# A change to a kernel

A Trainium2 kernel in raw Bass. Each change is traced through the code before it is run; then its result is given, and at the end why.

## The inputs

From the reference program:

~~~python
D_MODEL = 1024
BATCH = 1
SEQ = 256
DEPTH = 2
CTX_LEN = 256
GRID_W = 64
N_MIXERS = 2
EXPAND = 2
D_INNER = EXPAND * D_MODEL
MLSTM_HEADS = 4
MLSTM_HEAD_DIM = D_INNER // MLSTM_HEADS
CHUNK = 64
CONV_K = 3
FOURIER_GROUPS = 8
FOURIER_GROUP_DIM = D_INNER // FOURIER_GROUPS
N_MLSTM_LAYERS = (DEPTH + 1) // 2
N_FOURIER_LAYERS = DEPTH // 2
LAST_MLSTM = ((DEPTH - 1) // N_MIXERS) * N_MIXERS
EPS = 1e-6
H = MLSTM_HEADS
DH = MLSTM_HEAD_DIM
N_EVEN = (DEPTH + 1) // 2
N_ODD = DEPTH // 2
D_A = D_MODEL // 2
A_CONV = 3
D_B = D_MODEL // 2
POOL_WINDOWS = (2, 4, 8, 16)
POOL_GROUPS = len(POOL_WINDOWS)
POOL_GC = D_B // POOL_GROUPS
EV_IN = 3 * D_A + D_B
EV_MIX = D_A + D_B
D_C = D_MODEL // 2
HEAD_DIM = 64
H_C = D_C // HEAD_DIM
Q_BLOCK = 128
D_D = D_MODEL // 2
D_CONV = 31
OD_IN = 3 * D_C + H_C + 2 * D_D
OD_MIX = D_C + D_D
D_FF = int(math.ceil((8 * D_MODEL / 3) / 256) * 256)
ALPHA = (2.0 * DEPTH) ** 0.25
BETA = (8.0 * DEPTH) ** -0.25
LN_EPS = 1e-5
def setup_inputs(seed=0):
    out = dict(first_inputs(seed))
    for name, value in second_inputs(seed + 1).items():
        if name != "x":
            out[name + "_2"] = value
    return out
def setup_inputs(seed=0):
    import zlib
    import numpy as np
    out = dict(_drawn_inputs(seed))
    spreads = {}
    factors = {'m_conv_b': 2.893,
     'm_b_i': 21.848,
     'od_forget_b_2': 39.488,
     'od_dw_b_2': 8.0,
     'od_cn_g_2': 6.015,
     'od_cn_b_2': 21.749}
    for name, (base, spread) in spreads.items():
        noise = np.random.default_rng([zlib.crc32(name.encode()), seed]).standard_normal(out[name].shape)
        drawn = base * np.exp(spread * noise) if base else spread * noise
        out[name] = __import__('jax').numpy.asarray(drawn.astype(out[name].dtype))
    for name, factor in factors.items():
        out[name] = (out[name] * factor).astype(out[name].dtype)
    return out
~~~

## The kernel

This version passes the check below. Parts that the changes do not touch are left out, as marked.

~~~python
from contextlib import ExitStack
import numpy as np
import concourse.bass as bass
from concourse import mybir
F32 = mybir.dt.float32
F32R = mybir.dt.float32r
ALU = mybir.AluOpType
ACT = mybir.ActivationFunctionType
AX = mybir.AxisListType
P = 128
D = 1024
KD = D // P
SEQ = 256
CTX = 256
TOK = CTX + SEQ
E = 2048
KE = E // P
HEADS = 4
DH = E // HEADS
HC = DH // P
# ... lines 21 to 25 left out
KF = FF // P
HALF = 512
KH = HALF // P
FH = 8
FD = 64
TAPS = 31
# ... lines 32 to 36 left out
RING = 2
DFT_H = GD // 2 + 1
DFT_C = 2 * DFT_H
UNROLL = 4
SLOT = 2048
N_ADA0, N_XM, N_QK, N_OZ, N_ADA1, N_MOUT = 8, 8, 8, 16, 16, 8
N_FIN, N_FOUT, N_EVIN, N_EVOUT = 16, 8, 8, 4
N_FFI, N_FFO, N_ODIN, N_ODOUT = KF, KF // 2, 10, 4
STARTS = {}
# ... lines 46 to 51 left out
    STARTS[_name] = _at
    _at += _n
SLOTS = _at
# ... lines 55 to 82 left out
def since(kind, name):
    total = 0
    for other, (n, centred, split, keep) in NORMS.items():
        if other == name:
            return total
        total += {"mean": centred, "centred": centred * n, "var": 1, "root": 1, "hi": split * n,
                  "split": split * n, "out": keep * n}.get(kind, n)
class Chain:
    def __init__(self, eng, sem):
        self.eng, self.sem, self.base, self.n = eng, sem, 0, 0
    def step(self, ins):
        ins.then_inc(self.sem, 1)
        self.n += 1
    def join(self, back=0):
        self.eng.wait_ge(self.sem, self.base + self.n - back)
    def enter(self, i, per):
        self.start, self.per = self.n, per
        self.base, self.n = i * per + self.start, 0
    def leave(self, rounds):
        assert self.n == self.per, (self.n, self.per)
        self.base, self.n = 0, self.start + rounds * self.per
def program(nc, w_in, x_in, ctx_in, vec_in, vec2_in, cst_in, dft_in, fsel_in, row_in, out):
    with ExitStack() as ctx:
        sems = {}
        def S(name):
            if name not in sems:
                sems[name] = ctx.enter_context(nc.semaphore(name))
            return sems[name]
# ... lines 111 to 113 left out
        ring = sb("ring", (P, RING, SLOT))
# ... lines 115 to 119 left out
        rows = sb("rows", (FH, 8))
        ones_d = sb("ones_d", (P, P))
        ones_h = sb("ones_h", (P, P))
# ... lines 123 to 125 left out
        eps = sb("eps", (P, 2))
        rstd = sb("rstd", (P, TOK))
# ... lines 128 to 173 left out
        g_hi = sc("g_hi", (P, KF, SEQ), F32R)
        g_lo = sc("g_lo", (P, KF, SEQ), F32R)
        sq = sc("sq", (P, KD, SEQ))
        gate = sc("gate", (P, 2, SEQ))
        gated = sc("gated", (P, 4, SEQ))
        vec2 = sc("vec2", (P, VECS2))
        pad_a = sc("pad_a", (P, KH, 32 + SEQ))
# ... lines 181 to 193 left out
        acc31 = sc("acc31", (P, KH, SEQ))
        logit = sc("logit", (P, FH, 2, SEQ))
        probT = sc("probT", (P, 2, 2, SEQ))
        vtok = sc("vtok", (P, 2, HALF))
        frow = sc("frow", (FH, 5, SEQ))
        fsel = sc("fsel", (FH, FH, P))
        stat = sc("stat", (P, 3, 2 * FH))
        second.close()
        ps = ctx.enter_context(nc.psum_tensor("ps", [P, 8, 512], F32))
        def vcol(name, k=0, n=1):
            if name in VEC:
                return vec[:, bass.ds(VEC[name][0] + k, n)]
            return vec2[:, bass.ds(VEC2[name][0] + k, n)]
        def cc(name, a=0, b=None):
            o, n = CST[name]
            return cst[:, o + a:o + (n if b is None else b)]
        ident = cc("ident")
        gate_w = vcol("gate_w", 0, 48 * 16).rearrange("p (c g) -> p c g", g=16)
        forget_w = vcol("forget_w", 0, KD * FH).rearrange("p (k f) -> p k f", f=FH)
        pool_w = vcol("pool_w", 0, KH * P).rearrange("p (g d) -> p g d", d=P)
        wide_tiles = [w[:, :, :].rearrange("p s (k n) -> p s k n", k=8) for w in (w_hi, w_lo)]
        head_tiles = [w[:, :, :].rearrange("p s (k n) -> p s k n", k=4) for w in (w_hi, w_lo)]
        deep_tiles = [w[:, :, :].rearrange("p s (k n) -> p s k n", k=2) for w in (w_hi, w_lo)]
        acc = ps[:, 4:8, :].rearrange("p b n -> p (b n)").rearrange("p (m t) -> p m t", t=SEQ)
        mean_ps = ps[:, 0, 0:SEQ]
        var_ps = ps[:, 1, 0:SEQ]
        def wide(a, n):
            return a.rearrange("p (o t) -> p o t", o=1).to_broadcast([P, n, a.shape[1]])
        loaded = [S(f"weights_loaded_{s}") for s in range(RING)]
        block = ctx.enter_context(nc.Block())
        @block.sync
# ... lines 225 to 238 stand in the diff
                sp.dma_start(out[:, k], X[:, k, :]).then_inc(S("result_stored"), 16)
            sp.wait_ge(S("result_stored"), 32)
        @block.tensor
        def _(pe):
            mm = nc.tensor.matmul
            def slot(q0, body, t, u, i=0):
                for half in range(2):
                    pe.wait_ge(S("lo_ready"), i * (2 * UNROLL) + (2 * (q0 + u) + half + 1))
                    body(t, u % 4, (q0 + u) % 2, half)\
                        .then_inc(S("slot_done") if half else S("half_used"), 1)
            def walk(n, q0, body):
                for t in range(min(n, UNROLL)):
                    slot(q0, body, t, t)
                at = UNROLL
                if n // UNROLL > 2:
                    with pe.Fori(1, n // UNROLL) as i:
                        for u in range(UNROLL):
                            slot(q0, body, i * UNROLL + u, u, i)
                    at = n // UNROLL * UNROLL
                for t in range(at, n):
                    slot(q0, body, t, t)
            def triple(dst, w, x, start, stop):
                (w_h, w_l), (x_h, x_l) = w, x
                mm(dst, w_h, x_h, start=start, stop=False, skip_group_check=True)
                mm(dst, w_h, x_l, start=False, stop=False, skip_group_check=True)
                return mm(dst, w_l, x_h, start=False, stop=stop, skip_group_check=True)
            def project(n, name, x, moved, norm=None, before=0, last_slot=None):
                def body(t, u, s, half):
                    if half == 0 and (not isinstance(t, int) or t >= 4):
                        pe.wait_ge(moved, t + (before - 3))
                    if half == 0 and last_slot is not None and t == n - 1:
                        last_slot()
                    for k in range(4 * half, 4 * half + 4):
                        if norm is not None and isinstance(t, int) and t == 0:
                            pe.wait_ge(S("norm_split"), since("split", norm) + k + 1)
                        for b in range(2):
                            last = triple(ps[:, u, b * SEQ:(b + 1) * SEQ],
                                          [w[:, s, k, b * P:(b + 1) * P] for w in wide_tiles],
                                          [a[:, k, :] for a in x], k == 0 and b == 0, k == KD - 1)
                    return last
                walk(n, STARTS[name], body)
            def summing(x, wait, slots):
                def body(t, u, s, half):
                    wait(t * 2 + half, t)
                    for m in range(KD):
                        last = triple(acc[:, m, :], [w[:, s, half, m * P:(m + 1) * P] for w in deep_tiles],
                                      [a[:, t * 2 + half, :] for a in x],
                                      isinstance(t, int) and t == 0 and half == 0 and m % 2 == 0, half == 1)
                        if t == slots - 1 and half == 1 and m in (1, 3, 5):
                            last.then_inc(S("bank_summed"), 1)
                    return last
                return body
            def accumulate(n, name, x, wait):
                walk(n, STARTS[name], summing(x, wait, n))
            def column_sum(dst, weight, src, n, ready, done, before=0):
                for k in range(n):
                    if ready is not None:
                        pe.wait_ge(ready, before + k + 1)
                    last = mm(dst, weight, src(k), start=(k == 0), stop=(k == n - 1))
                last.then_inc(done, 1)
            pe.wait_ge(S("silc_split"), 1)
            def ada_rows(q, bank):
                def body(t, u, s, half):
                    for k in range(4 * half, 4 * half + 4):
                        for w in wide_tiles:
                            last = mm(ps[0:4, bank, u * SEQ:(u + 1) * SEQ], silc_parts[:, k, :], w[:, s, k, :],
                                      start=(k == 0 and w is wide_tiles[0]),
                                      stop=(k == KD - 1 and w is wide_tiles[1]), skip_group_check=True)
                    return last
                for u in range(2):
                    slot(q, body, u, u)
            def ada_turn(pair, bank, col):
                pe.wait_ge(S("ada_moved"), pair + 1)
# ... lines 312 to 315 left out
            for pair in range(N_ADA0 // 2):
                if pair >= 2:
                    pe.wait_ge(S("ada_moved"), pair - 1)
# ... lines 319 to 328 left out
            def xm_slot(t, u, i):
                for half in range(2):
                    pe.wait_ge(S("lo_ready"), i * 4 + (2 * (STARTS["xm"] + u) + half + 1))
# ... lines 332 to 348 left out
            for hd in range(HEADS):
                for part in range(2):
                    for half in range(2):
                        pe.wait_ge(S("lo_ready"), 2 * (STARTS["qk"] + 2 * hd + part) + half + 1)
# ... lines 353 to 436 left out
            def out_slots(a, z):
                body = summing((y_hi, y_lo), lambda c, t: pe.wait_ge(S("y_ready"), c // HC + 1), N_MOUT)
# ... lines 439 to 450 left out
            for n in range(HEADS):
# ... lines 452 to 454 left out
                pair = N_ADA0 // 2 + 2 * n
# ... lines 456 to 515 left out
            accumulate(N_FOUT, "fout", (g_hi, g_lo), lambda c, t: pe.wait_ge(S("fy_split"), c // 2 + 1))
# ... lines 517 to 524 left out
            accumulate(N_EVOUT, "evout", (g_hi, g_lo), lambda c, t: pe.wait_ge(S("evmix_split"), max(c + 1, KH)))
# ... lines 526 to 532 left out
            def forget():
                pe.wait_ge(S("norm_out"), since("out", "ffn0") + KD)
                for k in range(KD):
                    last = mm(ps[0:FH, 4, 0:SEQ], forget_w[:, k, :], X[:, k, :], start=(k == 0),
                              stop=(k == KD - 1))
                last.then_inc(S("forget_done"), 1)
            def odd_in(t, u, s, half):
                if half == 0 and t >= 4:
                    pe.wait_ge(S("odin_moved"), t - 3)
                if half == 0 and t == 3:
                    forget()
                for k in range(4 * half, 4 * half + 4):
                    if t == 0:
                        pe.wait_ge(S("norm_split"), since("split", "ffn0") + k + 1)
                    for b in range(2):
                        w = [a[:, s, k, b * P:(b + 1) * P] for a in wide_tiles]
                        x = [a[:, k, :] for a in (x_hi, x_lo)]
                        if t >= 8:
                            w, x = [a[:, k, b * P:(b + 1) * P] for a in (x_hi, x_lo)], \
                                [a[:, s, k, :] for a in wide_tiles]
                        last = triple(ps[:, u, b * SEQ:(b + 1) * SEQ], w, x, k == 0 and b == 0, k == KD - 1)
                return last
            walk(N_ODIN, STARTS["odin"], odd_in)
            pe.wait_ge(S("cum_ready"), 1)
# ... lines 557 to 569 stand in the diff
                    mm(ps[:, (hd + 2) % 4, t * SEQ:t * SEQ + n], U[lo:lo + FD, hd // 2, t * P:(t + 1) * P],
                       U[lo:lo + FD, KH + hd // 2, 0:n], start=True, stop=False)
# ... lines 572 to 584 stand in the diff
                    pe.wait_ge(S("probT_moved"), hd - 1)
                b = hd % 2
                nc.tensor.transpose(ps[:, b, 0:P], logit[:, hd, 0, 0:P], ident)
                nc.tensor.transpose(ps[:, b, P:2 * P], logit[:, hd, 1, 0:P], ident)
# ... lines 589 to 594 stand in the diff
                    turn(hd + 1)
# ... lines 596 to 608 stand in the diff
        def _(act):
            do = nc.scalar.activation
            chain = Chain(act, S("act_order"))
            def hi(q, i=0, per=0):
                if isinstance(q, int) and q >= SLOTS:
                    return
                act.wait_ge(loaded[q % RING], i * (16 * per // RING) + (q // RING + 1) * 16)
                for half in range(2):
                    if q >= 2:
                        act.wait_ge(S("slot_done" if half else "half_used"), i * per + (q - 1))
                    part = slice(half * SLOT // 2, (half + 1) * SLOT // 2)
                    do(w_hi[:, q % 2, part], ring[:, q % RING, part], ACT.Copy).then_inc(S("hi_ready"), 1)
            def load_root():
                chain.join()
                chain.step(do(warm[:, :], eps[:, 0:1], ACT.Sqrt))
            def units(n, name, body=None):
                q0 = STARTS[name]
                def unit(t, u, i=0):
                    if body is None and isinstance(t, int) and t == n - 1:
                        load_root()
                    hi(q0 + u + 2, i, UNROLL)
# ... lines 630 to 633 left out
                at = UNROLL
                if n // UNROLL > 2:
# ... lines 636 to 638 left out
                    at = (n // UNROLL - 1) * UNROLL
# ... lines 640 to 647 left out
            do(silc_parts[:, :, 0:2], silc[:, :, :], ACT.Copy).then_inc(S("silc_rounded"), 1)
# ... lines 649 to 655 left out
            act.dma_start(rows[:, :], row_in).then_inc(S("rows_ready"), 16)
            hi(2)
            act.wait_ge(S("ctx_ready"), 16)
            for k in range(KD):
                do(V[:, k, 0:CTX], xconv[:, k, 0:CTX], ACT.Square).then_inc(S("squares_0"), 1)
# ... lines 661 to 663 left out
            do(rstd[:, :], ps[:, 6, :], ACT.Sqrt, bias=eps[:, 0:1]).then_inc(S("root_0"), 1)
            hi(N_ADA0 - 2)
            hi(N_ADA0 - 1)
            for k in range(KD):
                if k in (0, 3):
                    hi(STARTS["xm"] + k // 3)
                for t, col, dst in ((0, 1, hc), (1, 0, hl)):
                    act.wait_ge(S("scaled_0"), 2 * k + t + 1)
                    do(dst[:, 0, k, :], V[:, k, t * CTX:t * CTX + SEQ], ACT.Identity,
                       bias=modl[:, k, col:col + 1]).then_inc(S("h_rounded"), 1)
# ... lines 674 to 678 left out
            def silu(i, u):
                for b in range(2):
                    act.wait_ge(S("conv_done"), i * 4 + (2 * u + b + 1))
                    a = xconv[:, i * 4 + (2 * u + b), :]
                    do(a, a, ACT.Silu).then_inc(S("xconv_ready"), 1)
# ... lines 684 to 691 left out
            def round_head(hd):
                if hd:
                    act.wait_ge(S("slot_done"), STARTS["qk"] + 2 * hd)
                for k in range(HC):
                    act.wait_ge(S("xconv_ready"), HC * hd + k + 1)
                    do(xsplit[:, 0, k, :], xconv[:, HC * hd + k, :], ACT.Copy).then_inc(S("xc_rounded"), 1)
# ... lines 698 to 755 left out
            def weigh(hd):
# ... lines 757 to 765 left out
                for d, t, lo, hi in ((0, 0, 0, SEQ), (0, 1, 0, SEQ), (0, 2, P, SEQ),
                                     (1, 0, 0, SEQ), (1, 1, 0, SEQ), (1, 3, 0, P)):
                    chain.step(do(w[:, d, t, lo:hi], ps[:, 0, d * SEQ + lo:d * SEQ + hi], ACT.Exp,
                                  bias=gcol[:, d, t, hd:hd + 1]))
# ... lines 770 to 778 left out
            def move_values(hd):
# ... lines 780 to 782 left out
                at = 4 if hd < HEADS - 1 else 0
                do(work(2 * (hd % 2)), ps[:, at:at + 2, :].rearrange("p b (c j) -> p (b c) j", c=2), ACT.Copy)\
                    .then_inc(S("heads_moved"), 1)
            def squares(hd):
# ... lines 787 to 790 left out
            def root(hd):
# ... lines 792 to 823 left out
            def norm(name, bias, n=KD, src=X, centred=True, split=True, keep=True):
                for k in range(n):
                    kind = "centred" if centred else "in"
                    act.wait_ge(S(f"norm_{kind}"), since(kind, name) + k + 1)
                    do(sq[:, k, :], src[:, k, :], ACT.Square).then_inc(S("norm_squares"), 1)
                act.wait_ge(S("norm_var"), since("var", name) + 1)
                e = 1 if centred else 0
                do(rstd[:, 0:SEQ], var_ps, ACT.Sqrt, bias=eps[:, e:e + 1]).then_inc(S("norm_root"), 1)
                def shift(dst, k, done):
                    act.wait_ge(S("norm_scaled"), since("scaled", name) + k + 1)
                    if bias is None:
                        do(dst[:, k, :], sq[:, k, :], ACT.Copy).then_inc(done, 1)
                    else:
                        do(dst[:, k, :], sq[:, k, :], ACT.Identity, bias=bias(k)).then_inc(done, 1)
# ... lines 838 to 857 left out
            for t in range(N_FIN):
                hi(STARTS["fin"] + t + 2)
                move_fin(t, t % 4)
                if t == 9:
                    act.wait_ge(S("dft_ready"), 16)
                    do(dft_parts[0], dft[:, :, :], ACT.Copy).then_inc(S("dft_rounded"), 1)
            for g in range(GROUPS):
                if g >= 2:
                    act.wait_ge(S("f_done"), g - 1)
                for n in range(2):
                    act.wait_ge(S("pq_done"), 2 * g + n + 1)
                    do(pq[0][:, g % 2, n, :], ps[:, 2 * (g % 2) + n, 0:DFT_C], ACT.Copy).then_inc(S("pq_rounded"), 1)
# ... lines 870 to 884 left out
            def feed_forward(l):
                def gating(t, u):
# ... lines 887 to 889 left out
                    do(gate[:, u % 2, :], ps[:, u, 0:SEQ], ACT.Silu).then_inc(S("gate_ready"), 1)
                units(N_FFI, f"ffi{l}", gating)
                units(N_FFO, f"ffo{l}")
                norm(f"ffn{l}", lambda k: vcol(f"ffn_b{l}", k), split=l == 0)
            feed_forward(0)
            def move_odin(t, u):
                act.wait_ge(S("slot_done"), STARTS["odin"] + t + 1)
                if t < 4:
                    if t >= 2:
                        act.wait_ge(S("odin_moved"), t - 1)
                    do(gate[:, t % 2, :], ps[:, t, SEQ:2 * SEQ], ACT.Sigmoid).then_inc(S("glu_ready"), 1)
                    return
                if t == 4:
                    act.wait_ge(S("odin_moved"), 4)
                if t < 8:
                    dst = U[:, 2 * (t - 4):2 * (t - 4) + 2, :]
                else:
                    dst = vtok[:, :, (t - 8) * SEQ:(t - 7) * SEQ]
                do(dst, ps[:, u, :].rearrange("p (b j) -> p b j", b=2), ACT.Copy)\
                    .then_inc(S("odin_moved"), 1)
            for t in range(N_ODIN):
                hi(STARTS["odin"] + t + 2)
# ... lines 912 to 923 stand in the diff
                    last = do(a, a, ACT.Exp, scale=FD ** -0.5, bias=stat[:, 1, 2 * hd + t:2 * hd + t + 1],
                              accum_out=stat[:, 2, 2 * hd + t:2 * hd + t + 1])
# ... lines 926 to 940 stand in the diff
                    act.wait_ge(S("attn_done"), hd - 1)
# ... lines 942 to 947 stand in the diff
            norm("mix1", lambda k: vcol("mix_b1", k))
            feed_forward(1)
        @block.gpsimd
        def _(pool):
            pair_op = nc.gpsimd.tensor_tensor
            def lo(q):
                for half in range(2):
                    pool.wait_ge(S("hi_ready"), 2 * q + half + 1)
                    part = slice(half * SLOT // 2, (half + 1) * SLOT // 2)
                    pair_op(w_lo[:, q % 2, part], ring[:, q % RING, part], w_hi[:, q % 2, part],
                        ALU.subtract).then_inc(S("lo_ready"), 1)
            pool.wait_ge(S("lo_ready"), 2 * STARTS["xm"])
            for q in range(STARTS["xm"], STARTS["qk"] + 2):
                lo(q)
            pool.wait_ge(S("slot_done"), STARTS["oz"])
            pool.wait_ge(S("vec_ready"), 16)
            for c in range(KE):
                a = xconv[:, c, CTX:TOK]
                nc.gpsimd.tensor_scalar(a, a, vcol("skip", c), None, ALU.mult).then_inc(S("skip_ready"), 1)
# ... lines 967 to 971 left out
            for t in range(N_OZ // 2):
# ... lines 973 to 976 left out
                for a in (o_sb[:, c, :], xconv[:, c, CTX:TOK]):
                    pair_op(a, a, z_sb[:, c, :], ALU.mult).then_inc(S("z_applied"), 1)
# ... lines 979 to 982 left out
            def rest_of_y(hd):
                pool.wait_ge(S("y_rounded"), hd + 1)
                c = slice(HC * hd, HC * hd + HC)
                pair_op(y_lo[:, c, :], work(2 * (hd % 2)), y_hi[:, c, :], ALU.subtract).then_inc(S("y_ready"), 1)
            pool.wait_ge(S("lo_ready"), 2 * (STARTS["ada1"] + 2))
# ... lines 988 to 994 left out
            for g in range(GROUPS):
                pool.wait_ge(S("fy_rounded"), g + 1)
                c = slice(2 * g, 2 * g + 2)
                pair_op(g_lo[:, c, :], zf[:, c, :], g_hi[:, c, :], ALU.subtract).then_inc(S("fy_split"), 1)
            pool.wait_ge(S("norm_in"), since("in", "rmsf") + KD)
            for a in (pad_a, pad_b, pad_c, pad_d):
                nc.gpsimd.memset(a[:, :, 0:32], 0.0).then_inc(S("pads_clear"), 1)
            for c in range(2 * KH):
                pool.wait_ge(S("evmix_rounded"), c + 1)
                src = U[:, 3 * KH + c if c < KH else c - KH, :]
                pair_op(g_lo[:, c, :], src, g_hi[:, c, :], ALU.subtract).then_inc(S("evmix_split"), 1)
            def feed_forward(l):
                def rest(t, u):
                    pool.wait_ge(S("ffi_rounded"), t + (N_FFI * l + 1))
                    pair_op(g_lo[:, t, :], gated[:, u, :], g_hi[:, t, :], ALU.subtract).then_inc(S("ffi_split"), 1)
                for t in range(4):
                    rest(t, t)
                with pool.Fori(1, N_FFI // 4) as i:
                    for u in range(4):
                        rest(i * 4 + u, u)
                for t in range(N_FFI // 4 * 4, N_FFI):
                    rest(t, t % 4)
# ... lines 1017 to 1029 stand in the diff
            v = nc.vector
            chain = Chain(dve, S("dve_order"))
            def lo(q, i=0, per=0, halves=(0, 1)):
                if isinstance(q, int) and q >= SLOTS:
                    return
                for half in halves:
                    dve.wait_ge(S("hi_ready"), i * (2 * per) + (2 * q + half + 1))
                    part = slice(half * SLOT // 2, (half + 1) * SLOT // 2)
                    v.tensor_tensor(w_lo[:, q % 2, part], ring[:, q % RING, part], w_hi[:, q % 2, part],
                                    ALU.subtract).then_inc(S("lo_ready"), 1)
            def units(n, name, body=None):
                q0 = STARTS[name]
                for t in range(min(n, UNROLL)):
                    lo(q0 + t + 2, halves=() if body is None and t == n - 1 else (0, 1))
                    if body is not None:
                        body(t, t)
                at = UNROLL
                if n // UNROLL > 2:
                    with dve.Fori(1, n // UNROLL - 1) as i:
                        for u in range(UNROLL):
                            lo(q0 + u + 2, i, UNROLL)
                            if body is not None:
                                body(i * UNROLL + u, u)
                    at = (n // UNROLL - 1) * UNROLL
# ... lines 1054 to 1060 left out
            v.memset(ones_h[:, :], 1.0 / HALF).then_inc(S("ones_ready"), 1)
# ... lines 1062 to 1068 left out
            for pair in range(N_ADA0 // 2):
# ... lines 1070 to 1075 left out
                dve.wait_ge(S("slot_done"), 2 * pair + 2)
                if pair >= 2:
                    dve.wait_ge(S("ada_turned"), pair - 1)
                v.tensor_copy(arow[:, pair % 2, :], ps[0:4, 2 + pair % 2, :]).then_inc(S("ada_moved"), 1)
# ... lines 1080 to 1088 left out
            v.scalar_tensor_tensor(scl[:, KD:2 * KD], modl[:, KD:2 * KD, 0], 1.0, vcol("norm_g0", 0, KD),
                                   ALU.add, ALU.mult).then_inc(S("mod0_ready"), 1)
# ... lines 1091 to 1100 left out
            for k in range(KD):
                v.scalar_tensor_tensor(V[:, k, 0:CTX], xconv[:, k, 0:CTX], scl[:, k:k + 1], rstd[:, 0:CTX],
                                       ALU.mult, ALU.mult).then_inc(S("scaled_0"), 1)
                v.scalar_tensor_tensor(V[:, k, CTX:TOK], X[:, k, :], scl[:, KD + k:KD + k + 1],
                                       rstd[:, CTX:TOK], ALU.mult, ALU.mult).then_inc(S("scaled_0"), 1)
# ... lines 1106 to 1134 left out
            def split_head(hd):
                for k in range(HC):
                    dve.wait_ge(S("xc_rounded"), HC * hd + k + 1)
                    v.tensor_tensor(xsplit[:, 1, k, :], xconv[:, HC * hd + k, :], xsplit[:, 0, k, :],
                                    ALU.subtract).then_inc(S("xc_split"), 1)
# ... lines 1140 to 1338 left out
            norm("rms1", lambda k: scl[:, 2 * KD + k:2 * KD + k + 1], False,
                 bias=lambda k: modl[:, 3 * KD + k, 0:1], late=STARTS["fin"] + 1)
# ... lines 1341 to 1351 left out
            def rest_of_pq(g):
                for n in range(2):
                    dve.wait_ge(S("pq_rounded"), 2 * g + n + 1)
                    v.tensor_tensor(pq[1][:, g % 2, n, :], ps[:, 2 * (g % 2) + n, 0:DFT_C], pq[0][:, g % 2, n, :],
                                    ALU.subtract).then_inc(S("pq_moved"), 1)
            rest_of_pq(0)
            for g in range(GROUPS):
# ... lines 1359 to 1365 left out
                v.tensor_copy(g_hi[:, 2 * g:2 * g + 2, :], a).then_inc(S("fy_rounded"), 1)
# ... lines 1367 to 1394 left out
            def taps():
                chain.join()
                for t in range(KH):
                    chain.step(v.tensor_scalar(U[:, t, :], pad_d[:, t, 30:30 + SEQ], vcol("ev_conv", 3 * t), None,
                                               ALU.mult))
                for k in (1, 2):
                    for t in range(KH):
                        chain.join(KH - 1)
                        chain.step(v.scalar_tensor_tensor(U[:, t, :], pad_d[:, t, 30 + k:30 + k + SEQ],
                                                          vcol("ev_conv", 3 * t + k), U[:, t, :],
                                                          ALU.mult, ALU.add))
            def pool_out():
                dve.wait_ge(S("pool_done"), 1)
                for g in range(KH):
# ... lines 1409 to 1412 left out
                    v.tensor_copy(g_hi[:, g, :], U[:, 3 * KH + g, :]).then_inc(S("evmix_rounded"), 1)
# ... lines 1414 to 1438 left out
            for t in range(KH):
                chain.join(KH - 1 - t)
                v.tensor_copy(g_hi[:, KH + t, :], U[:, t, :]).then_inc(S("evmix_rounded"), 1)
# ... lines 1442 to 1445 left out
            def feed_forward(l):
                def gating(t, u):
# ... lines 1448 to 1450 left out
                    v.tensor_tensor(gated[:, u, :], gate[:, u % 2, :], ps[:, u, SEQ:2 * SEQ], ALU.mult)\
                        .then_inc(S("ffi_moved"), 1)
                    dve.wait_ge(S("ffi_moved"), t + (N_FFI * l + 1))
                    v.tensor_copy(g_hi[:, t, :], gated[:, u, :]).then_inc(S("ffi_rounded"), 1)
# ... lines 1455 to 1457 left out
                norm(f"ffn{l}", lambda k: vcol(f"ffn_g{l}", k), True, bias=lambda k: vcol(f"ffn_b{l}", k),
                     split=l == 0, late=STARTS[after[f"ffo{l}"]] + 1)
            feed_forward(0)
            chain.step(v.memset(frow[:, 4, :], 1.0))
            def gated_unit(t):
                dve.wait_ge(S("glu_ready"), t + 1)
                v.tensor_tensor(pad_a[:, t, 32:], gate[:, t % 2, :], ps[:, t, 0:SEQ], ALU.mult)\
                    .then_inc(S("odin_moved"), 1)
            def taps(k, pair):
                for t in pair:
                    chain.join(1)
# ... lines 1469 to 1566 stand in the diff
                 late=STARTS["ffi1"] + 1)
            feed_forward(1)
def _columns(a):
    a = np.asarray(a)
    return np.moveaxis(a.reshape(*a.shape[:-1], -1, P), -1, 0)
def _wide_slots(w, order=None):
    blocks = w.reshape(KD, P, -1, P)
    if order is not None:
        blocks = blocks[:, :, order]
# ... lines 1576 to 1582 left out
def _stream(a):
# ... lines 1584 to 1588 left out
    w_in = _wide_slots(a["m_w_in"][0])
# ... lines 1590 to 1624 left out
    def put(name, value, rows=P):
# ... lines 1626 to 1639 left out
def kernel(**inputs):
# ... lines 1641 to 1643 left out
    rows = np.zeros((FH, 8), np.float32)
# ... lines 1645 to 1658 left out
~~~

## The check

Each version is built for the chip and then run in the instruction-level simulator with its race detector on. The run must end, and the outputs must be finite and agree with the reference within bounds. A version can fail by a data race, a semaphore race, a deadlock, NaN or inf, wrong values, a read of memory that it has not written, or a refusal by the build. The simulator fills memory that was never written with NaN and refuses most reads of bytes that still belong to an earlier tile.

## Change 1, to the kernel above

~~~diff
--- before.py
+++ after.py
@@ -225,14 +225,20 @@
         def _(sp):
             for s in range(RING):
                 sp.dma_start(ring[:, s, :], w_in[s]).then_inc(loaded[s], 16)
-            with sp.Fori(0, SLOTS // RING - 1) as i:
-                for s in range(RING):
-                    sp.wait_ge(S("lo_ready"), i * (2 * RING) + 2 * s + 2)
-                    sp.dma_start(ring[:, s, :], w_in[i * RING + (RING + s)]).then_inc(loaded[s], 16)
-            for s in range(SLOTS % RING):
-                q = SLOTS - 1
+            def load_run(a, z):
+                with sp.Fori(a // RING - 1, z // RING - 1) as i:
+                    for s in range(RING):
+                        sp.wait_ge(S("lo_ready"), i * (2 * RING) + 2 * s + 2)
+                        sp.dma_start(ring[:, s, :], w_in[i * RING + (RING + s)]).then_inc(loaded[s], 16)
+            turned = range(STARTS["odout"] // RING * RING, -(-STARTS["ffi1"] // RING) * RING)
+            load_run(RING, turned.start)
+            for q in turned:
+                at = q
+                if STARTS["odout"] <= q < STARTS["ffi1"]:
+                    at = STARTS["odout"] + (q - STARTS["odout"] + N_ODOUT // 2) % N_ODOUT
                 sp.wait_ge(S("lo_ready"), 2 * (q - RING) + 2)
-                sp.dma_start(ring[:, q % RING, :], w_in[q]).then_inc(loaded[q % RING], 16)
+                sp.dma_start(ring[:, q % RING, :], w_in[at]).then_inc(loaded[q % RING], 16)
+            load_run(turned.stop, SLOTS)
             for half in range(2):
                 k = slice(half * KD // 2, (half + 1) * KD // 2)
                 sp.wait_ge(S("norm_out"), since("out", "ffn1") + (half + 1) * KD // 2)
@@ -557,13 +563,8 @@
             pe.wait_ge(S("fsel_ready"), 16)
             for hd in range(FH):
                 pe.wait_ge(S("odin_moved"), 8 if hd < 2 else N_ODIN)
-                if hd == 4:
-                    column_sum(ps[:, 4, 0:SEQ], ones_h[:, :], lambda k: acc31[:, k, :], KH, S("norm_in"),
-                               S("norm_mean"), since("in", "conv"))
-                    column_sum(ps[:, 5, 0:SEQ], ones_h[:, :], lambda k: sq[:, k, :], KH, S("norm_squares"),
-                               S("norm_var"), since("squares", "conv"))
                 if hd >= 4:
-                    pe.wait_ge(S("logits_moved"), hd - 3)
+                    pe.wait_ge(S("logits_copied"), hd - 3)
                 lo = FD * (hd % 2)
                 for t in range(2):
                     n = P * (t + 1)
@@ -572,13 +573,6 @@
                     last = mm(ps[:, (hd + 2) % 4, t * SEQ:t * SEQ + n], fsel[:, hd, :],
                               frow[:, 3, 0:n], start=False, stop=True)
                 last.then_inc(S("logits_done"), 1)
-            def mixed(c, t):
-                pe.wait_ge(S("conv_split"), min(c, KH - 1) + 1)
-                if c >= KH:
-                    pe.wait_ge(S("attn_split"), c - KH + 1)
-            body = summing((g_hi, g_lo), mixed, N_ODOUT)
-            for t in range(N_ODOUT // 2):
-                slot(STARTS["odout"], body, t, t)
             def turn(hd):
                 pe.wait_ge(S("prob_ready"), hd + 1)
                 if hd >= 2:
@@ -589,6 +583,7 @@
                 nc.tensor.transpose(ps[:, b, 3 * P:4 * P], logit[:, hd, 1, P:2 * P], ident)\
                     .then_inc(S("probT_done"), 1)
             pe.wait_ge(S("logits_moved"), FH)
+            pe.wait_ge(S("logits_copied"), FH)
             turn(0)
             for hd in range(FH):
                 if hd + 1 < FH:
@@ -596,13 +591,34 @@
                 pe.wait_ge(S("probT_moved"), hd + 1)
                 b, lo, c = hd % 2, FD * (hd % 2), hd // 2
                 if c >= 2 and hd % 2 == 0:
-                    pe.wait_ge(S("attn_moved"), c - 1)
+                    pe.wait_ge(S("attn_split"), c - 1)
                 mm(ps[lo:lo + FD, 2 + c % 2, 0:SEQ], vtok[:, 0, hd * FD:(hd + 1) * FD], probT[:, b, 0, :],
                    start=True, stop=False, skip_group_check=True)
                 mm(ps[lo:lo + FD, 2 + c % 2, P:SEQ], vtok[:, 1, hd * FD:(hd + 1) * FD], probT[:, b, 1, P:SEQ],
                    start=False, stop=True, skip_group_check=True).then_inc(S("attn_done"), 1)
-            for t in range(N_ODOUT // 2, N_ODOUT):
+            def mixed_slot(t):
+                def body(t, u, s, half):
+                    c = (KH + 2 * t + half) % (2 * KH)
+                    if c >= KH:
+                        pe.wait_ge(S("attn_split"), c - KH + 1)
+                    else:
+                        pe.wait_ge(S("conv_split"), c + 1)
+                    for m in range(KD):
+                        last = triple(acc[:, m, :], [w[:, s, half, m * P:(m + 1) * P] for w in deep_tiles],
+                                      [a[:, c, :] for a in (g_hi, g_lo)],
+                                      t == 0 and half == 0 and m % 2 == 0, half == 1)
+                        if t == N_ODOUT - 1 and half == 1 and m in (1, 3, 5):
+                            last.then_inc(S("bank_summed"), 1)
+                    return last
                 slot(STARTS["odout"], body, t, t)
+            mixed_slot(0)
+            column_sum(mean_ps, ones_h[:, :], lambda k: acc31[:, k, :], KH, S("norm_in"),
+                       S("norm_mean"), since("in", "conv"))
+            mixed_slot(1)
+            column_sum(var_ps, ones_h[:, :], lambda k: sq[:, k, :], KH, S("norm_squares"),
+                       S("norm_var"), since("squares", "conv"))
+            mixed_slot(2)
+            mixed_slot(3)
             norm("mix1", True)
             feed_forward(1)
         @block.scalar
@@ -912,12 +928,10 @@
                 move_odin(t, t % 4)
                 if t == 4:
                     softplus_of_minus(frow[:, 0, :], frow[:, 1, :], S("forget_moved"), S("forget_log"))
-            for k in range(KH):
-                act.wait_ge(S("norm_centred"), since("centred", "conv") + k + 1)
-                do(sq[:, k, :], acc31[:, k, :], ACT.Square).then_inc(S("norm_squares"), 1)
-            act.wait_ge(S("norm_var"), since("var", "conv") + 1)
-            do(rstd[:, 0:SEQ], ps[:, 5, 0:SEQ], ACT.Sqrt, bias=eps[:, 1:2]).then_inc(S("norm_root"), 1)
-            for hd in range(FH):
+            def copied(hd):
+                act.wait_ge(S("logits_moved"), hd + 1)
+                do(logit[:, hd, 1, 0:P], ps[:, (hd + 2) % 4, 2 * P:3 * P], ACT.Copy).then_inc(S("logits_copied"), 1)
+            def exponentials(hd):
                 act.wait_ge(S("max_ready"), hd + 1)
                 for t in range(2):
                     a = logit[:, hd, t, :]
@@ -926,15 +940,24 @@
                     if t == 0:
                         chain.step(last)
                 last.then_inc(S("exp_ready"), 1)
-                if hd == 1:
-                    for k in range(KH):
-                        act.wait_ge(S("norm_scaled"), since("scaled", "conv") + k + 1)
-                        do(g_hi[:, k, :], acc31[:, k, :], ACT.Silu, bias=vcol("cn_b", k))\
-                            .then_inc(S("conv_hi"), 1)
-                        do(sq[:, k, :], acc31[:, k, :], ACT.Silu, bias=vcol("cn_b", k))\
-                            .then_inc(S("conv_whole"), 1)
-            hi(STARTS["odout"] + 2)
-            hi(STARTS["odout"] + 3)
+            def weighed(hd):
+                act.wait_ge(S("sum_ready"), hd + 1)
+                for t in range(2):
+                    a = logit[:, hd, t, :]
+                    last = do(a, a, ACT.Copy, scale=stat[:, 2, 2 * hd + t:2 * hd + t + 1])
+                    if t == 0:
+                        chain.step(last)
+                last.then_inc(S("prob_ready"), 1)
+            for hd in range(FH + 2):
+                if hd < FH:
+                    copied(hd)
+                if 1 <= hd <= FH:
+                    exponentials(hd - 1)
+                if hd >= 2:
+                    weighed(hd - 2)
+            def round_attention(c):
+                act.wait_ge(S("attn_done"), 2 * c + 2)
+                do(g_hi[:, KH + c, :], ps[:, 2 + c % 2, 0:SEQ], ACT.Copy).then_inc(S("attn_rounded"), 1)
             for hd in range(FH):
                 act.wait_ge(S("probT_done"), hd + 1)
                 if hd >= 2:
@@ -942,6 +965,20 @@
                 chain.step(do(probT[:, hd % 2, 0, :], ps[:, hd % 2, 0:SEQ], ACT.Copy))
                 do(probT[:, hd % 2, 1, P:SEQ], ps[:, hd % 2, 3 * P:4 * P], ACT.Copy)\
                     .then_inc(S("probT_moved"), 1)
+                if hd % 2 and hd >= 3:
+                    round_attention((hd - 3) // 2)
+            round_attention(KH - 1)
+            load_root()
+            hi(STARTS["odout"] + 2)
+            for k in range(KH):
+                act.wait_ge(S("norm_centred"), since("centred", "conv") + k + 1)
+                do(sq[:, k, :], acc31[:, k, :], ACT.Square).then_inc(S("norm_squares"), 1)
+            hi(STARTS["odout"] + 3)
+            act.wait_ge(S("norm_var"), since("var", "conv") + 1)
+            do(rstd[:, 0:SEQ], var_ps, ACT.Sqrt, bias=eps[:, 1:2]).then_inc(S("norm_root"), 1)
+            for k in range(KH):
+                act.wait_ge(S("norm_scaled"), since("scaled", "conv") + k + 1)
+                do(sq[:, k, :], acc31[:, k, :], ACT.Silu, bias=vcol("cn_b", k)).then_inc(S("conv_whole"), 1)
             hi(STARTS["odout"] + 4)
             load_root()
             hi(STARTS["odout"] + 5)
@@ -1017,13 +1054,6 @@
             pool.wait_ge(S("norm_in"), since("in", "mix0") + KD)
             nc.gpsimd.memset(logit[:, :, 0, P:SEQ], NEG).then_inc(S("logit_clear"), 1)
             feed_forward(0)
-            pool.wait_ge(S("lo_ready"), 2 * (STARTS["odin"] + 2))
-            for q in range(STARTS["odin"] + 2, STARTS["odout"] + 2):
-                lo(q)
-            for c in range(KH):
-                pool.wait_ge(S("attn_rounded"), c + 1)
-                pair_op(g_lo[:, KH + c, :], gated[:, c, :], g_hi[:, KH + c, :], ALU.subtract)\
-                    .then_inc(S("attn_split"), 1)
             feed_forward(1)
         @block.vector
         def _(dve):
@@ -1469,98 +1499,106 @@
                     chain.step(v.scalar_tensor_tensor(acc31[:, t, :], pad_a[:, t, bass.ds(k + 2, SEQ)],
                                                       vcol("dw_w", k * KH + t), acc31[:, t, :],
                                                       ALU.mult, ALU.add))
-            def looped_taps(k0, pair):
-                with dve.Fori(0, 2) as i:
-                    chain.enter(i, 2 * 7)
-                    for k in range(7):
-                        taps(i * 7 + (k0 + k), pair)
-                chain.leave(2)
-            for pair in ((0, 1), (2, 3)):
-                for t in pair:
-                    if t < 2:
-                        gated_unit(t)
-                    dve.wait_ge(S("odin_moved"), t + 1)
-                    chain.step(v.tensor_scalar(acc31[:, t, :], pad_a[:, t, 2:2 + SEQ], vcol("dw_w", t),
-                                               vcol("dw_b", t), ALU.mult, ALU.add))
-                looped_taps(1, pair)
-                if pair[0] == 0:
-                    gated_unit(2)
-                    gated_unit(3)
-                    dve.wait_ge(S("forget_done"), 1)
-                    v.tensor_scalar(frow[:, 0, :], ps[0:FH, 4, 0:SEQ], rows[0:FH, 4:5], None, ALU.add)\
-                        .then_inc(S("forget_moved"), 1)
-                looped_taps(15, pair)
-                taps(TAPS - 2, pair)
+            def convolved(k0, k1, pair):
+                for k in range(k0, k1):
+                    taps(k, pair)
+            def first_tap(t):
+                dve.wait_ge(S("odin_moved"), t + 1)
+                chain.step(v.tensor_scalar(acc31[:, t, :], pad_a[:, t, 2:2 + SEQ], vcol("dw_w", t),
+                                           vcol("dw_b", t), ALU.mult, ALU.add))
+            def final_tap(pair):
                 chain.join()
                 for t in pair:
                     v.scalar_tensor_tensor(acc31[:, t, :], pad_a[:, t, TAPS + 1:TAPS + 1 + SEQ],
                                            vcol("dw_w", (TAPS - 1) * KH + t), acc31[:, t, :],
                                            ALU.mult, ALU.add).then_inc(S("norm_in"), 1)
-                if pair[0] == 0:
-                    dve.wait_ge(S("forget_log"), 1)
-                    chain.step(v.scalar_tensor_tensor(frow[:, 0, :], frow[:, 0, :], 0.0, frow[:, 1, :],
-                                                      ALU.min, ALU.subtract))
-                    chain.join()
-                    chain.step(v.tensor_tensor_scan(frow[:, 2, :], frow[:, 4, :], frow[:, 0, :], 0.0,
-                                                    ALU.mult, ALU.add))
-                    chain.join()
-                    v.tensor_scalar(frow[:, 3, :], frow[:, 2, :], -float(FD) ** 0.5, None, ALU.mult)\
-                        .then_inc(S("cum_ready"), 1)
-            dve.wait_ge(S("norm_mean"), since("mean", "conv") + 1)
-            for k in range(KH):
-                v.tensor_tensor(acc31[:, k, :], acc31[:, k, :], ps[:, 4, 0:SEQ], ALU.subtract)\
-                    .then_inc(S("norm_centred"), 1)
-            dve.wait_ge(S("norm_centred"), since("centred", "conv") + KH)
+            for t in (0, 1):
+                lo(STARTS["odin"] + 2 + t)
+                gated_unit(t)
+                first_tap(t)
+            convolved(1, 3, (0, 1))
+            lo(STARTS["odin"] + 4)
+            gated_unit(2)
+            convolved(3, 6, (0, 1))
+            lo(STARTS["odin"] + 5)
+            gated_unit(3)
+            dve.wait_ge(S("forget_done"), 1)
+            v.tensor_scalar(frow[:, 0, :], ps[0:FH, 4, 0:SEQ], rows[0:FH, 4:5], None, ALU.add)\
+                .then_inc(S("forget_moved"), 1)
+            for t in range(6, 10):
+                convolved(4 * t - 18, 4 * t - 14, (0, 1))
+                lo(STARTS["odin"] + t)
+            dve.wait_ge(S("forget_log"), 1)
+            chain.step(v.scalar_tensor_tensor(frow[:, 0, :], frow[:, 0, :], 0.0, frow[:, 1, :],
+                                              ALU.min, ALU.subtract))
+            chain.join()
+            chain.step(v.tensor_tensor_scan(frow[:, 2, :], frow[:, 4, :], frow[:, 0, :], 0.0,
+                                            ALU.mult, ALU.add))
+            chain.join()
+            v.tensor_scalar(frow[:, 3, :], frow[:, 2, :], -float(FD) ** 0.5, None, ALU.mult)\
+                .then_inc(S("cum_ready"), 1)
+            convolved(22, 26, (0, 1))
+            lo(STARTS["odout"])
+            convolved(26, TAPS - 1, (0, 1))
+            final_tap((0, 1))
+            lo(STARTS["odout"] + 1)
+            for t in (2, 3):
+                first_tap(t)
             def masked(hd):
                 dve.wait_ge(S("logits_done"), hd + 1)
                 a = ps[:, (hd + 2) % 4, :]
                 chain.step(v.tensor_tensor(logit[:, hd, 0, 0:P], a[:, 0:P], cc("mask_b"), ALU.add))
-                chain.step(v.tensor_tensor(logit[:, hd, 1, P:SEQ], a[:, 3 * P:4 * P], cc("mask_b"), ALU.add))
-                v.tensor_copy(logit[:, hd, 1, 0:P], a[:, 2 * P:3 * P]).then_inc(S("logits_moved"), 1)
+                v.tensor_tensor(logit[:, hd, 1, P:SEQ], a[:, 3 * P:4 * P], cc("mask_b"), ALU.add)\
+                    .then_inc(S("logits_moved"), 1)
             def maximum(hd):
                 dve.wait_ge(S("logits_moved"), hd + 1)
+                dve.wait_ge(S("logits_copied"), hd + 1)
                 chain.step(v.tensor_reduce(stat[:, 0, 2 * hd:2 * hd + 2], logit[:, hd, :, :], AX.X, ALU.max))
                 chain.join()
                 v.tensor_scalar(stat[:, 1, 2 * hd:2 * hd + 2], stat[:, 0, 2 * hd:2 * hd + 2], -FD ** -0.5, None,
                                 ALU.mult).then_inc(S("max_ready"), 1)
+            def sum_inverse(hd):
+                dve.wait_ge(S("exp_ready"), hd + 1)
+                r = stat[:, 2, 2 * hd:2 * hd + 2]
+                v.reciprocal(r, r).then_inc(S("sum_ready"), 1)
             dve.wait_ge(S("logit_clear"), 1)
-            chain.join()
-            for hd in range(FH):
-                masked(hd)
-                if hd >= 1:
+            for hd in range(FH + 2):
+                if hd < FH:
+                    masked(hd)
+                if 1 <= hd <= FH:
                     chain.join()
                     maximum(hd - 1)
-                if hd == 2:
-                    dve.wait_ge(S("norm_root"), since("root", "conv") + 1)
-                    chain.step(v.reciprocal(rstd[:, 0:SEQ], rstd[:, 0:SEQ]))
-                    chain.join()
-                    for k in range(KH):
-                        v.scalar_tensor_tensor(acc31[:, k, :], acc31[:, k, :], vcol("cn_g", k), rstd[:, 0:SEQ],
-                                               ALU.mult, ALU.mult).then_inc(S("norm_scaled"), 1)
-                if hd == 6:
-                    for k in range(KH):
-                        dve.wait_ge(S("conv_hi"), k + 1)
-                        dve.wait_ge(S("conv_whole"), k + 1)
-                        v.tensor_tensor(g_lo[:, k, :], sq[:, k, :], g_hi[:, k, :], ALU.subtract)\
-                            .then_inc(S("conv_split"), 1)
+                if hd >= 2:
+                    sum_inverse(hd - 2)
+                convolved(1 + hd, 2 + hd, (2, 3))
+            for c in range(KH):
+                convolved(11 + 3 * c, 14 + 3 * c, (2, 3))
+                dve.wait_ge(S("attn_rounded"), c + 1)
+                v.tensor_tensor(g_lo[:, KH + c, :], ps[:, 2 + c % 2, 0:SEQ], g_hi[:, KH + c, :], ALU.subtract)\
+                    .then_inc(S("attn_split"), 1)
+            convolved(23, TAPS - 1, (2, 3))
+            final_tap((2, 3))
+            lo(STARTS["odout"] + 2)
+            dve.wait_ge(S("norm_mean"), since("mean", "conv") + 1)
+            for k in range(KH):
+                v.tensor_tensor(acc31[:, k, :], acc31[:, k, :], mean_ps, ALU.subtract)\
+                    .then_inc(S("norm_centred"), 1)
+            lo(STARTS["odout"] + 3)
+            dve.wait_ge(S("norm_root"), since("root", "conv") + 1)
+            chain.step(v.reciprocal(rstd[:, 0:SEQ], rstd[:, 0:SEQ]))
             chain.join()
-            maximum(FH - 1)
-            for hd in range(FH):
-                dve.wait_ge(S("exp_ready"), hd + 1)
-                r = stat[:, 2, 2 * hd:2 * hd + 2]
-                chain.step(v.reciprocal(r, r))
-                chain.join()
-                chain.step(v.tensor_scalar(logit[:, hd, 0, :], logit[:, hd, 0, :], r[:, 0:1], None, ALU.mult))
-                v.tensor_scalar(logit[:, hd, 1, :], logit[:, hd, 1, :], r[:, 1:2], None, ALU.mult)\
-                    .then_inc(S("prob_ready"), 1)
-            dve.wait_ge(S("lo_ready"), 2 * (STARTS["odout"] + 2))
-            lo(STARTS["odout"] + 2)
-            lo(STARTS["odout"] + 3)
-            for c in range(KH):
-                dve.wait_ge(S("attn_done"), 2 * c + 2)
-                v.tensor_copy(gated[:, c, :], ps[:, 2 + c % 2, 0:SEQ]).then_inc(S("attn_moved"), 1)
-                dve.wait_ge(S("attn_moved"), c + 1)
-                v.tensor_copy(g_hi[:, KH + c, :], gated[:, c, :]).then_inc(S("attn_rounded"), 1)
+            dve.wait_ge(S("norm_centred"), since("centred", "conv") + KH)
+            for k in range(KH):
+                v.scalar_tensor_tensor(acc31[:, k, :], acc31[:, k, :], vcol("cn_g", k), rstd[:, 0:SEQ],
+                                       ALU.mult, ALU.mult).then_inc(S("norm_scaled"), 1)
+            for k in range(KH + 1):
+                if k < KH:
+                    dve.wait_ge(S("conv_whole"), k + 1)
+                    v.tensor_copy(g_hi[:, k, :], sq[:, k, :]).then_inc(S("conv_hi"), 1)
+                if k:
+                    dve.wait_ge(S("conv_hi"), k)
+                    v.tensor_tensor(g_lo[:, k - 1, :], sq[:, k - 1, :], g_hi[:, k - 1, :], ALU.subtract)\
+                        .then_inc(S("conv_split"), 1)
             lo(STARTS["ffi1"])
             residual("mix1", "odout", 4, scaled_term)
             norm("mix1", lambda k: vcol("mix_g1", k), True, bias=lambda k: vcol("mix_b1", k),
~~~

### Trace

1. Hunks, in order.
 - SP: the weight stream is split into `load_run`, an unrolled `turned` range with the odout slots rotated by two, and `load_run` again.
 - PE logits: the two conv `column_sum` calls leave; the wait becomes `logits_copied`.
 - PE: `mixed` and the early odout slots leave; a wait on `logits_copied` FH is added before `turn(0)`.
 - PE tail: `attn_split` replaces `attn_moved`; `mixed_slot` 0..3 is interleaved with mean (bank 0) and var (bank 1) sums.
 - ACT: `copied`, `exponentials`, `weighed`, `round_attention`; the conv norm is moved late.
 - Pool: the odin/odout `lo` and attention remainders leave.
 - DVE: takes that `lo` work, unrolls the 31 taps and interleaves them with softmax and attention.

2. SP counts. D_FF = 2816, so KF = 22 if FF is D_FF (its line is left out). The slots sum to 8+8+8+16+16+8+16+8+8+4 = 100, then 22+11 = 133, 10+4 = 147, 22+11 = 180. If STARTS follows program order, odin = 133, odout = 143, ffi1 = 147. `turned` is 142..147. `load_run(2,142)` runs i = 0..69 and loads 2..141. 142 loads itself; 143→145, 144→146, 145→143, 146→144; 147 itself. `load_run(148,180)` starts at i = 73, waiting 4*73+2 = 294 = 2*146+2, which is `lo` of slot 146. Its last trip, i = 88, loads 178 and 179. The dropped `SLOTS % RING` tail has zero trips. The old tail wait and each new wait free ring slot q-2 in the same way.

3. Does the rotation match the PE? `c = (KH + 2 * t + half) % (2 * KH)` gives 4,5 / 6,7 / 0,1 / 2,3. Original odout slots 2,3,0,1 hold those contraction blocks. `start` falls on t=0, half 0, even m, once per acc bank; odd m finds its bits cleared in that bank. Every c is summed once, so the sum is unchanged apart from order.

4. DVE takes over `lo`. ACT runs `hi(odin+t+2)` and then `move_odin(t)`. DVE does `lo(odin+2)`, `gated_unit(0)`, `lo(odin+3)`, `gated_unit(1)`. `hi(odin+2)` needs only slot odin, whose `lo` was done by the `late` argument of ffn0. PE slot 2 then gets its `lo`, allowing `hi(odin+4)`. `move_odin(2)` waits `odin_moved` 1, given by `gated_unit(0)`. Slot 3 and `forget` finish before `gated_unit(3)`, and `forget_moved` follows. `move_odin(4)` waits `odin_moved` 4, already given; PE slot 4 needs 1. Could softplus block `hi(odin+7)` while DVE awaits it? DVE signals `forget_moved` before `lo(odin+6)`, so no. The last, `lo(odout+1)`, needs `hi` at ACT t=9 and slot odin+9, whose `lo` came at t=9 of the DVE loop. No cycle; `lo_ready` stays in q order with one writer here.

5. Tap ranges. Pair (0,1): 1–2, 3–5, 6–9, 10–13, 14–17, 18–21, 22–25, 26–29, final 30. Pair (2,3): hd 0..9 gives k = 1..10, then 11–13, 14–16, 17–19, 20–22, 23–29, final 30. `chain.join(1)` before each tap leaves only the newest chain step open. That step is the other member of the pair or a softmax step, never the same acc31 column. `final_tap` joins fully.

6. Logit banks. Is DVE's read of a bank over when PE rewrites it on `logits_copied` alone? `copied(hd)` opens with `act.wait_ge(S("logits_moved"), hd + 1)`, signalled by the second DVE add, so `logits_copied` hd-3 carries both readers. ACT and DVE never read that bank together. The removed `chain.join()` before the loop protected acc31 chain steps only, and `logit_clear` is still awaited. `maximum` waits for both `logits_moved` and `logits_copied`.

7. Softmax pipeline. Trip 0: DVE masked(0), ACT copied(0). Trip 1: masked(1), maximum(0); copied(1), exponentials(0). Trip 2: masked(2), maximum(1), `sum_inverse(0)` waiting `exp_ready` 1; ACT copied(2), exponentials(1), weighed(0). Trip 4: masked(4) needs PE after `logits_copied` 1, given in trip 0. Trip 9: `sum_inverse(7)`, `weighed(7)`. Each wait points to an earlier trip or an earlier action of the same trip. The in-place ACT scaling follows `sum_ready`, which follows `exp_ready`.

8. Is `do(a, a, ACT.Copy, scale=stat[...])` legal? The Trainium skill's ScalarE pages allow scale as a `[128,1]` per-partition pointer; they mention special Copy operand handling in the back end without detail. The stat column is `[P,1]`, fp32, SBUF. No printed rule refuses it; a small doubt remains.

9. Attention. At hd=4 PE waits `attn_split` 1: ACT rounds c=0 at hd=3 after `attn_done` 2, and DVE subtracts after k=11..13. Head 4 needs `probT_moved` 5, which ACT gives with `attn_done` 3. At hd=6 `attn_split` 2 comes from ACT's hd=5 call, awaiting `attn_done` 4. At ACT hd=7, `attn_done` 6 precedes round c=2; the last rounding waits 8. No cycle. Bank 2 or 3 is rewritten only after DVE's subtract, and that subtract follows `attn_rounded`, so ACT and DVE never share the bank. The subtract has one PSUM input. The earlier PE readers of `g_hi`/`g_lo` precede `attn_done` on PE.

10. Conv norm. `mean_ps` is bank 0 and `var_ps` bank 1, last held by transposes of heads 6 and 7; PE has waited `probT_moved` 8. acc is banks 4..7, and bank 4's forget row was read before `cum_ready`. `mixed_slot(0)` needs `attn_split` 2 and `lo(odout)`, both made. ACT `hi(odout+2)` follows slot odout. DVE then does `lo(odout+2)` and awaits `norm_mean`, whose four `norm_in` came before. Squares precede `hi(odout+3)`, which needs `mixed_slot(1)` with `attn_split` 4. DVE's `lo(odout+3)` stands before `norm_root`, and ACT issues `hi(odout+3)` before the root, so both proceed.

11. `sq` is overwritten by Silu after `norm_scaled`; that follows `norm_root`, hence `norm_var`, so PE's read is over. DVE copies to `g_hi`, then subtracts after `conv_hi`. `mixed_slot(2)` and `(3)` wait `conv_split` 1..4. `hi(odout+4)` then waits for slot odout+2, which does not need it. `since` counts for conv keep their totals.

12. Pool now goes straight from `feed_forward(0)` to `(1)`; its first wait is `ffi_rounded` 23, raised after mix1 by DVE, itself downstream of the PE reads of `g_lo`. The new semaphores `logits_copied` and `sum_ready` replace `attn_moved` in number, about one more.

13. No fault found. The riskiest new access is PE rewriting a logit bank after `logits_copied`; it is closed by the `logits_moved` wait at the head of `copied`. The remaining risk lies in unseen STARTS lines and the Copy with a pointer scale. The forecast is a pass.

Verdict before the run: it passes the check (chance of passing: 83 in 100).

### Result

The version passed the check. It also gave the right result on a Trainium2 chip.

## Why change 1 passed

A near version failed with a data race:

~~~text
PsumBankConflict: PSUM bank conflict (core 0): DVE READ(ps) and the earlier Activation READ(ps) both use PSUM bank 2, partitions 0-31, and nothing orders them: the earlier instruction is Activation instruction #690 and engine DVE is only synchronized with Activation instructions through #688.
Prior Instruction I-9511 : ACT Activation wait:S[logits_done]>=1 out=[dt.float32@logit_set+256:[[4096, 128], [1, 128]]] in=[dt.float32@ps_set+1280:[[4096, 128], [1, 128]], 0, 1, 0] func=ActivationFunctionType.Copy  update:S[logits_copied]++1
[cut]
~~~

From that version to this one:

~~~diff
--- before.py
+++ after.py
@@ -565,5 +565,4 @@
                 pe.wait_ge(S("odin_moved"), 8 if hd < 2 else N_ODIN)
                 if hd >= 4:
-                    pe.wait_ge(S("logits_moved"), hd - 3)
                     pe.wait_ge(S("logits_copied"), hd - 3)
                 lo = FD * (hd % 2)
@@ -931,5 +930,5 @@
                     softplus_of_minus(frow[:, 0, :], frow[:, 1, :], S("forget_moved"), S("forget_log"))
             def copied(hd):
-                act.wait_ge(S("logits_done"), hd + 1)
+                act.wait_ge(S("logits_moved"), hd + 1)
                 do(logit[:, hd, 1, 0:P], ps[:, (hd + 2) % 4, 2 * P:3 * P], ACT.Copy).then_inc(S("logits_copied"), 1)
             def exponentials(hd):
~~~

The easiest place to break is a logit bank. The change takes the third read away from DVE, where `v.tensor_copy(logit[:, hd, 1, 0:P], ...)` ran in the queue behind the two mask adds, and gives it to ACT, a second engine on the same bank.

`act.wait_ge(S("logits_moved"), hd + 1)` in `copied` keeps it right: ACT reads only after DVE's second add has signalled. `logits_copied` therefore also carries DVE's reads, so PE can rewrite the bank on `logits_copied` alone.

The near version waited there on `logits_done`, which only shows that PE had finished. Its message fits head 0: bank (0+2)%4 = 2, offset 1280 = 2*512+256, `wait:S[logits_done]>=1`, `update:S[logits_copied]++1`. The other access is a DVE read of bank 2. It is likely a mask add in `masked(0)`, since the printed part of the message does not name that instruction. DVE was "only synchronized with Activation instructions through #688", while the copy is #690.

The rule is stated both by the message and by the Trainium skill's PSUM page: two engines on one bank and quadrant collide, even read against read. That page reports error 1004 and mostly wrong data on the chip. The near version on a chip: not run.

The trace in hindsight. The forecast was right. Step 6 decided it: it asked who still reads the bank and closed the question with the `logits_moved` wait at the head of `copied`. Step 13 named the same line. Two side remarks, in steps 4 and 6, are wrong, and neither touches the forecast. Recounted: 180 slots, 294 = 2*146+2, the rotation 145, 146, 143, 144, and the tap ranges.

Step 2 rested on left-out lines for `STARTS` and `FF`, and step 4 on the unprinted `after` table behind the `late` argument. Step 4 also credits `late` with the `lo` of slot odin. The printed `late=STARTS[after[f"ffo{l}"]] + 1` points one slot further, to odin+1 if `after` names odin. Step 6 says that the removed `chain.join()` protected acc31 chain steps. In the old code, which the diff prints here, the `chain.join()` before the last tap of pair (2, 3) had already closed every chain step, so the removed one waited on nothing new.

The result settles step 8's doubt: ACT `Copy` with a per-partition `scale` builds and runs, and the chip run gave the right result.

To carry over. When one of several reads of a PSUM bank moves to another engine, check that one of the two readers waits on the other's completion and not only on the matmul's, because two reads of one bank and quadrant also collide.
